# A change to a kernel

A Trainium2 kernel in raw Bass. Each change is traced through the code before it is run; then its result is given, and at the end why.

## The inputs

From the reference program:

~~~python
D_MODEL = 2048
BATCH = 1
SEQ = 256
DEPTH = 1
CHUNK = 64
D_MIX = D_MODEL
NORM_EPS = 1e-6
DSA_WIDTH = D_MIX // 2
DSA_HEAD_DIM = 128
DSA_HEADS = DSA_WIDTH // DSA_HEAD_DIM
IDX_HEADS = 16
IDX_DIM = 64
TOPK_MAX = 256
ROPE_THETA = 10000.0
RWKV_WIDTH = D_MIX - DSA_WIDTH
RWKV_HEAD_DIM = 64
RWKV_HEADS = RWKV_WIDTH // RWKV_HEAD_DIM
DECAY_LORA = 64
AICL_LORA = 64
GATE_LORA = 160
GN_EPS = 64e-5
N_GROUPS = 4
EXPERTS_PER_GROUP = 4
N_EXPERTS = N_GROUPS * EXPERTS_PER_GROUP
TOP_K_IN_GROUP = 2
D_EXPERT = 512
DSA_SPLITS = (DSA_WIDTH, DSA_WIDTH, DSA_WIDTH, IDX_HEADS * IDX_DIM, IDX_DIM, IDX_HEADS)
RWKV_SPLITS = (RWKV_WIDTH, DECAY_LORA, RWKV_WIDTH, RWKV_WIDTH, AICL_LORA, GATE_LORA)
DSA_COLS = sum(DSA_SPLITS)
RWKV_COLS = sum(RWKV_SPLITS)
IN_COLS = DSA_COLS + RWKV_COLS
MIX_WIDTH = D_MODEL // 2
N_BRANCHES = 3
EPS = 1e-6
CHUNK_2 = 128
GM_WIDTH = MIX_WIDTH
GM_GROUP_CH = 128
GM_GROUPS = GM_WIDTH // GM_GROUP_CH
S5_WIDTH = MIX_WIDTH
S5_GROUP_CH = 16
def setup_inputs(seed=0):
    out = dict(first_inputs(seed))
    for name, value in second_inputs(seed + 1).items():
        if name != "x":
            out[name + "_2"] = value
    return out
def setup_inputs(seed=0):
    import zlib
    import numpy as np
    out = dict(_drawn_inputs(seed))
    spreads = {}
    factors = {'q_gain': 6.494,
     'k_gain': 8.0,
     'k_k': 24.227,
     'ln_x_w': 16.124,
     'ln_x_b': 24.054,
     'b_route_group': 8.0,
     'b_route_expert': 29.539,
     'b_gate_2': 7.335,
     'gm_norm_g_2': 43.128,
     's5_lambda_re_2': 64.0,
     's5_lambda_im_2': 50.304,
     's5_log_dt_2': 51.856,
     's5_b_re_2': 64.0,
     's5_b_im_2': 64.0,
     's5_c_re_2': 64.0,
     's5_c_im_2': 64.0,
     's5_b_glu_2': 200.0,
     'g_ffn': 4.439,
     'gm_b_s_2': 19.545,
     's5_w_glu_2': 17.887,
     'norm1_g_2': 4.545,
     's5_d_2': 3.271,
     'norm2_g_2': 8.0}
    for name, (base, spread) in spreads.items():
        noise = np.random.default_rng([zlib.crc32(name.encode()), seed]).standard_normal(out[name].shape)
        drawn = base * np.exp(spread * noise) if base else spread * noise
        out[name] = __import__('jax').numpy.asarray(drawn.astype(out[name].dtype))
    for name, factor in factors.items():
        out[name] = (out[name] * factor).astype(out[name].dtype)
    return out
~~~

## The kernel

This version passes the check below. Parts that the changes do not touch are left out, as marked.

~~~python
from contextlib import ExitStack
import numpy as np
import concourse.bass as bass
from concourse import mybir
F32 = mybir.dt.float32
F32R = mybir.dt.float32r
ALU = mybir.AluOpType
ACT = mybir.ActivationFunctionType
AX_X = mybir.AxisListType.X
P = 128
T = 256
D = 2048
KT = D // P
MIX = D // 2
MT = MIX // P
CH = 64
NCH = T // CH
TT = T // P
IDX_HEADS = 16
# ... lines 20 to 23 left out
UNIT = 2048
RING = 4
WORK = 27600
PIECE = 2 * UNIT
BANKS = 4
S5_TILES = 32
# ... lines 30 to 42 left out
    for before, x in zip(experts, experts[1:]):
        phases += [(*x, "G"), (*before, "D"), (*x, "U")]
    return [(*phase, k) for phase in phases + [(*experts[-1], "D")] for k in range(4)]
def moe_order():
    large, small = moe_phases([(0, j) for j in range(EPG)]), moe_phases(SMALL)
    mean = sum(matmuls(unit[0]) for unit in large + small) / (len(large) + len(small))
    order, done = [], 0
    while small or large:
# ... lines 51 to 55 left out
        order.append((pick or large).pop(0))
# ... lines 57 to 65 left out
def moe_banks():
    taken, turned, place, before = [0] * BANKS, 0, {}, {}
    small = [0]
    def take(key, bank):
        place[key] = bank, taken[bank]
        taken[bank] += 1
# ... lines 72 to 88 left out
            tiles(*x, "T")
# ... lines 90 to 130 left out
for _name, _cols in [("head64", 128), ("perm128", 128), ("perm64", 128), ("up_strict64", CH), ("up_incl64", CH),
                     ("lo_diag16", CH), ("up_diag16", CH), ("lo_in32", CH), ("lo_in64", CH), ("ident64", CH), ("reset", 256),
# ... lines 133 to 138 left out
def constants():
# ... lines 140 to 150 left out
    chunk = lambda a: np.where(i < CH, a, np.roll(a, -CH, axis=1))[:, 0:CH]
# ... lines 152 to 162 left out
    put("reset", (t % CH != 0)[None, :])
# ... lines 164 to 171 left out
HEADS = slice(0, CH), slice(CH, P)
# ... lines 173 to 196 left out
def pairs_in_order(body, ahead):
    order = [(0, name) for names in ahead.values() for name in names]
    for p in range(MT):
        for name in body:
            order.append((p, name))
            if p + 1 < MT:
                order += [(p + 1, n) for n in ahead.get(name, ())]
    return order
# ... lines 205 to 219 stand in the diff
def filling():
    upto = []
    for p in range(MT):
        steps = [step for step in PE_RW if max(step[0] - (step[1] not in PE_BODY), 0) == p]
        share = np.cumsum([FILL_FIRST[name] if not p and not r and name in FILL_FIRST else FILL.get(name, 2)
                           for r, name in steps])
# ... lines 226 to 229 left out
def build(nc, A, out):
    ctx = ExitStack()
    with ctx:
        def sb(name, shape):
            return ctx.enter_context(nc.sbuf_tensor(name, shape, F32))
        def sem(name):
            return ctx.enter_context(nc.semaphore(name))
        V = sb("V", [P, NV])
        RS = sb("RS", [P, T])
        SS, MS, RT = sb("SS", [P, 4, TT, 4]), sb("MS", [P, 4, TT]), sb("RT", [P, 4, TT])
        ORD = ctx.enter_context(nc.sbuf_tensor("ORD", [P, NG], mybir.dt.int32))
# ... lines 241 to 248 stand in the diff
            shapes += [(f"work{i}", [P, n]) for i, n in enumerate(pieces)]
            spaced = []
            for i, shape in enumerate(shapes):
                spaced += [(f"gap{i}", [P, GAPS[i - 1]])] if 1 <= i <= len(GAPS) and GAPS[i - 1] else []
                spaced.append(shape)
            return spaced
        def split_memory(kind, suffix, pieces):
            with ExitStack() as c:
                all_of_them = [(n, c.enter_context(nc.sbuf_tensor(n + suffix, shape, kind))) for n, shape in places(pieces)]
                return [tensor for n, tensor in all_of_them if not n.startswith("gap")]
        def split_places(kind, suffix, pieces):
            with ExitStack() as c:
                all_of_them = [(n, c.enter_context(nc.sbuf_tensor(n + suffix, shape, kind))) for n, shape in places(pieces)]
                return [tensor for n, tensor in all_of_them if not n.startswith("gap")][6:]
# ... lines 263 to 270 stand in the diff
            return C[:, CON[name][0]:CON[name][1]]
        def vec(name, i=0):
            return V[:, VEC[name][0] + i:VEC[name][0] + i + 1]
        taken = [0]
        def area(n, at=None):
            if at is not None:
                taken[0] = at
            a = work[:, taken[0]:taken[0] + n]
            taken[0] += n
            assert taken[0] <= WORK, taken[0]
            return a
        def cube(a, n):
            return a.rearrange("p (a b) -> p a b", a=n)
        def rounded_floats(at, n):
            assert at % PIECE + n <= PIECE
            return work_r[at // PIECE][:, at % PIECE:at % PIECE + n]
        def rounded(at, n):
            return cube(rounded_floats(at, n * T), n)
# ... lines 289 to 306 left out
        AR_ = Steps(sem("rwkv_act"), ACT_RW)
        DR = Steps(sem("rwkv_dve"), DVE_RW)
# ... lines 309 to 326 left out
        r_sq, r_ms, r_rt, r_turn, h_hi, h_lo = ([sem(f"residual{q}_{n}") for q in range(4)] for n in (
# ... lines 328 to 348 left out
        R_, K_, V_ = (area(T) for _ in range(3))
        EW, EA, G_, CS, CP, KK2, RN, PIN, PINV, PPREV, AM, KM, BON = (area(T) for _ in range(13))
        AR = area(2 * T).rearrange("p (tt a n) -> p tt a n", tt=TT, a=2)
        BT_, KT_ = area(T), area(T)
        TOK = cube(area(3 * T), 3 * NCH)
        VTOK_, BTOK, KTOK = (TOK[:, NCH * _s:NCH * _s + NCH, :] for _s in range(3))
        MBK = area(2 * T).rearrange("p (c a n) -> p c a n", c=NCH, a=2)
        MKK = area(2 * T).rearrange("p (c a n) -> p c a n", c=NCH, a=2)
        MAB, DA, EE, FF, DT, D2, D2T, Q_ = (cube(area(4 * CH), 4) for _ in range(8))
        TM, GM = D2T, DT
        ZB = cube(area((NCH - 1) * CH), NCH - 1)
        ZP, W_ = area(CH), area(CH)
        U_ = cube(area(NCH * CH), NCH)
        Y_, YC = area(T), area(T)
        ENDS = area(NCH)
        ARD, BTOKD, KTOKD = (cube(area((NCH - 1) * P), NCH - 1) for _ in range(3))
        MKD, QD = (cube(area(NCH * P), NCH) for _ in range(2))
        YSQ, G_IN = KK2, DA.rearrange("p n a -> p (n a)")
        ONES = KT_[:, 0:P]
# ... lines 368 to 380 left out
        MX, NMX, SUM, RSUM = (area(16) for _ in range(4))
        assert taken[0] <= 6 * PIECE
# ... lines 383 to 392 left out
        def slots(t, low=0):
            return XG[:, t * PIECE + low * UNIT:t * PIECE + low * UNIT + UNIT]
        def gathered(k, low=0):
            return XG[:, :].rearrange("p (t n) -> p t n", t=TILES)[:, 0:TILES - low, low * UNIT + k * P:low * UNIT + k * P + P]
        H_HI, H_LO = rounded(0, KT), rounded(PIECE, KT)
        tok = [rounded_floats(5 * PIECE + q * UNIT, UNIT) for q in range(2)] + [yt_r[:, q * UNIT:q * UNIT + UNIT] for q in range(2)]
        TOK_HI = [a[:, 0:1024].rearrange("p (tt n) -> p tt n", tt=TT) for a in tok]
        TOK_LO = [a[:, 1024:2048].rearrange("p (tt n) -> p tt n", tt=TT) for a in tok]
# ... lines 401 to 406 left out
        W_HI_MOE_AT = 5 * PIECE
        SEL_AT = 6 * PIECE
        SEL = cube(rounded_floats(SEL_AT, TT * TILES * P), TT)
        BACK = cube(rounded_floats(SEL_AT + TT * TILES * P, TILES * T), TILES)
        ROUTE, ROUTE_HI, ROUTE_LO = C[:, 0:432], C_r[:, 512:944], C_r[:, 1024:1456]
# ... lines 412 to 414 left out
        G1, G2, G3, GH, GO = (cube(area(TT * NG), TT) for _ in range(5))
        E1, E2, E3, O0, O1 = (cube(area(TT * NE), TT) for _ in range(5))
        m1, m2, m3, pg, v0, v1, vs, KEY = (area(TT) for _ in range(8))
        SIZE, RANK, BASE, ORDF, TOP = (area(NG) for _ in range(5))
        HOT0 = area(TT)
        CMP = cube(area(NG * NG), NG)
        KEYS, C5 = cube(area(TT * NG), TT), cube(area(TT * (EPG + 1)), TT)
        CW0, CW = cube(area(TT * EPG), TT), cube(area(TILES * EPG), TILES)
        COMB = cube(area(TILES * (EPG + 1)), TILES)
        S5IN = cube(area(MT * T, 0), MT)
        UV = cube(area(2 * MT * T), 2 * MT)
# ... lines 426 to 438 stand in the diff
        lab, cd, cda, rot, xr, tr = (area(n) for n in (2048, 2048, 2048, 2048, 1024, 1024))
        LAB = lab.rearrange("p (c b n) -> p c b n", c=2, b=MT)
        CD, CDA = by_tile(cd), by_tile(cda)
        ROT = rot.rearrange("p (b c n) -> p b c n", b=2, c=2)
        BBD, BBD2 = by_tile(lab), by_tile(rot)
# ... lines 444 to 447 left out
        POW = xt[:, 0:2048].rearrange("p (f c i n) -> p f c i n", f=2, c=2, i=S5_TILES)
        PT2 = xt[:, 2048:4096].rearrange("p (c n) -> p c n", c=2)
        PB = PT2[:, :, :].rearrange("p c n -> p (c n)").rearrange("p (c n) -> p c n", c=4)
        GVT = xt[:, 0:2048].rearrange("p (tt n) -> p tt n", tt=TT)
        AVT = xt[:, 2048:4096].rearrange("p (tt n) -> p tt n", tt=TT)
        SPAT = cube(area(MT * P, gates_at + 28 * T), MT)
        SPAT_B = area(MT * P)
        ZS, LN_, SP_, WW = (cube(area(2 * 384), 2) for _ in range(4))
# ... lines 456 to 462 stand in the diff
        YA_LO, YA_HI = rounded(MT * T, MT), rounded(2 * MT * T, MT)
        YC_LO, YC_HI = rounded(3 * MT * T, MT), rounded(0, MT)
        YB = YT[:, 0:MT, :]
        SQF = SQ[:, :, :].rearrange("p a t -> p (a t)")
        DIAG = RS[:, :].rearrange("p (tt n) -> p tt n", tt=TT)
        PARTS = [(("g_ffn", H_HI, H_LO)), ("norm1", YT_r, HT_r), ("norm2", H2_HI, H2_LO)]
# ... lines 469 to 474 left out
        def wait_bank(eng, use, more=0):
            if use >= BANKS:
                eng.wait_ge(free_bank(use), times_taken(use) + more)
        def wait_taken(eng, use, more=0):
# ... lines 479 to 495 left out
        def high_half(h):
# ... lines 497 to 500 left out
            return rounded_floats(6 * PIECE, UNIT // 2) if h // 2 >= V_UNIT else sq_r
# ... lines 502 to 504 left out
        def half_high(act, h):
# ... lines 506 to 509 left out
            act.activation(high_half(h), ring[:, u % RING, c], ACT.Copy).then_inc(w_hi, 1)
# ... lines 511 to 525 left out
        def weights(u):
            return (ring[:, slot(u), :] if slot(u) < RING else C[:, 0:UNIT] if slot(u) == RING else
                    work[:, (2 + LAST) * PIECE - UNIT:(2 + LAST) * PIECE])
# ... lines 529 to 531 left out
        def split_high(act, u, more=0, first=False):
# ... lines 533 to 535 left out
            for h in range(2):
                c = slice(h * UNIT // 2, (h + 1) * UNIT // 2)
                act.activation(w_high(u)[:, c], weights(u)[:, c], ACT.Copy).then_inc(w_hi, 1)
# ... lines 539 to 544 left out
        def four_high(act, dst, src, q):
            act.activation(dst[:, 4 * q:4 * q + 4, :], src[:, 4 * q:4 * q + 4, :], ACT.Copy).then_inc(x_hi, 1)
        def four_low(dve, dst, src, high, q, n):
            c = slice(4 * q, 4 * q + 4)
            dve.wait_ge(x_hi, n + 1)
            dve.tensor_tensor(dst[:, c, :], src[:, c, :], high[:, c, :].bitcast(F32), ALU.subtract).then_inc(x_lo, 1)
        def turned(q, k):
            return PX[:, k // 2 % 3, k % 2 * T:k % 2 * T + T]
        def tile_high(act, q, k):
            weight, high, _ = PARTS[q]
            act.wait_ge(r_turn[q], k // 2 + 1)
            act.activation(high[:, k, :], turned(q, k), ACT.Copy, scale=vec(weight, k)).then_inc(h_hi[q], 1)
# ... lines 557 to 566 left out
        def _(sp):
# ... lines 568 to 599 left out
        def _(pe):
# ... lines 601 to 692 left out
            def act(p, name):
                pe.wait_ge(AR_.sem, AR_.at(p, name))
            def dve(p, name):
                pe.wait_ge(DR.sem, DR.at(p, name))
            def done(mm, p, name):
                mm.then_inc(PR.sem, PR.step(p, name))
                fill(PE_AT[p, name])
            def low_rank(p):
                if p:
                    dve(p - 1, "z0")
# ... lines 703 to 706 left out
                done(pe.matmul(PX[:, 2, T:2 * T], GUP[:, 1, cols], LO[:, 2, :], start=False, stop=True), p, "lora")
                act(p, "kk2")
                done(pe.matmul(PX[:, 3, T:2 * T], con("head64"), KK2, start=True, stop=True), p, "kks")
            def pair(p):
                dve(p, "bt")
                if p:
                    dve(p - 1, "var")
                act(p, "lora")
                pe.matmul(PX[:, 3, T:2 * T], con("head64"), AM, start=True, stop=True)
                for n in range(3 * NCH):
                    src, c = (V_, BT_, KT_)[n // NCH], n % NCH
                    for hs in HEADS:
# ... lines 719 to 741 stand in the diff
                            o = PX[rows, bank, n * CH:n * CH + CH]
                            r = right[rows, n, :] if right is not None else con("ident64")[rows, :]
                            mm = pe.matmul(o, left[rows, n, :], r, start=True, stop=True)
# ... lines 745 to 765 stand in the diff
                    done(four(1, left, Q_), p, "t" + t)
                    act(p, "t" + t)
                    dve(p, "g" + t)
                    done(four(3 if t == "16" else 2, TM, GM), p, "inv32" if t == "16" else "inv64")
                def outputs(c):
                    tt, cs = c // 2, slice(64 * (c % 2), 64 * (c % 2) + 64)
                    y = PX[:, 3, c * CH:c * CH + CH]
                    if c:
                        for hs in HEADS:
                            pe.matmul(y[hs, :], ZB[hs, c - 1, :], AR[hs, tt, 1, cs], start=True, stop=False,
                                      skip_group_check=True)
                    for hs in HEADS:
                        pe.matmul(y[hs, :], U_[hs, c, :], MBK[hs, c, 1, :], start=(c == 0), stop=False, skip_group_check=True)
                    for hs in HEADS:
                        mm = pe.matmul(y[hs, :], VTOK_[hs, c, :], MKK[hs, c, 1, :], start=False, stop=True,
                                       skip_group_check=True)
                    return mm
                for c in range(NCH):
                    if c == 1 and p + 1 < MT:
                        act(p + 1, "lora")
                    if c == 0:
                        dve(p, "q64")
                        pe.wait_ge(s_blocks, 3 * p + 3)
                    else:
                        dve(p, f"z{c - 1}")
                        pe.matmul(PX[:, 0, 0:CH], ARD[:, c - 1, :], ZB[:, c - 1, :], start=True, stop=False)
                    done(pe.matmul(PX[:, 0, 0:CH], MKD[:, c, :], VTOK_[:, c, :], start=(c == 0), stop=True), p, f"W{c}")
                    if c + 1 == NCH:
# ... lines 794 to 796 left out
                    done(pe.matmul(PX[:, 1, 0:CH], QD[:, c, :], W_, start=True, stop=True), p, f"U{c}")
                    act(p, f"U{c}")
                    if c + 1 < NCH:
                        pe.matmul(PX[:, 2, 0:CH], BTOKD[:, c, :], U_[:, c, :], start=True, stop=False)
                        done(pe.matmul(PX[:, 2, 0:CH], KTOKD[:, c, :], VTOK_[:, c, :], start=False, stop=True), p, f"Z{c}")
# ... lines 802 to 808 left out
                done(pe.matmul(PX[:, 0, 0:T], con("head64"), Y_, start=True, stop=True), p, "gn1")
                act(p, "ysq")
                done(pe.matmul(PX[:, 1, 0:T], con("head64"), YSQ, start=True, stop=True), p, "gn2")
# ... lines 812 to 1250 left out
            def block_of_hidden(i, first=False):
                u, use = U0["mlp"], B0["mlp"]
                for t in range(KT):
                    split_unit(u + t, use + t, H2_HI, H2_LO, more=i * 32, free=i * 6,
# ... lines 1255 to 1264 left out
        def _(act):
# ... lines 1266 to 1273 left out
            for k in range(KT):
                act.wait_ge(s_x[k // 4], 16)
                act.activation(HT_r[:, k, :], X0[:, k, :], ACT.Copy, scale=vec("g_mix", k)).then_inc(x_tiles, 1)
            half_high(act, 2)
            half_high(act, 3)
            act.dma_start(C[:, :], A["constants"]).then_inc(s_con, 16)
# ... lines 1280 to 1282 left out
            act.dma_start(LORA, A["lora"]).then_inc(s_lora, 16)
# ... lines 1284 to 1301 left out
            def mix(what, dst):
                m, u = MIX_ORDER.index(what), P1_AT[what]
                act.wait_ge(free_bank(u), u // BANKS + 1)
                act.activation(dst, MBF[:, m % 3, 0:T], ACT.Copy, scale=vec("mu", MU_COL[what])).then_inc(s_mixed, 1)
# ... lines 1306 to 1324 left out
            def pe(p, name):
                round_ahead(p, name)
                act.wait_ge(PR.sem, PR.at(p, name))
            def dve(p, name):
                act.wait_ge(DR.sem, DR.at(p, name))
            def done(ins, p, name):
                ins.then_inc(AR_.sem, AR_.step(p, name))
# ... lines 1332 to 1334 left out
            def low_rank(p):
                pe(p, "lora")
                act.activation(EW, PX[:, 0, T:2 * T], ACT.Tanh, scale=0.5, bias=HALVED[:, p:p + 1])
                act.activation(EA, PX[:, 1, T:2 * T], ACT.Tanh, scale=0.5, bias=HALVED[:, 8 + p:9 + p])
                done(act.activation(G_IN, PX[:, 2, T:2 * T], ACT.Copy), p, "lora")
# ... lines 1340 to 1343 left out
                done(act.activation(PPREV, CP, ACT.Exp, scale=-DECAY), p, "exps")
            def key_norms(p):
                act.activation(SS[:, 3, 0, 0:1], con("ones")[:, 0:1], ACT.Ln)
                dve(p, "kmax")
                link(act.activation(RN, RN, ACT.Ln))
                done(act.activation(RN, RN, ACT.Exp, scale=-0.5), p, "rn")
            def pair(p):
                ahead = p + 1 < MT
# ... lines 1352 to 1372 stand in the diff
                    pe(p, "t" + t)
                    done(four(TM, 0), p, "t" + t)
                if ahead:
                    mix(("k", p + 1), K_)
                for c in range(NCH):
                    pe(p, f"W{c}")
                    done(act.activation(W_, PX[:, 0, 0:CH], ACT.Copy), p, f"W{c}")
                    pe(p, f"U{c}")
                    done(act.activation(U_[:, c, :], PX[:, 1, 0:CH], ACT.Copy), p, f"U{c}")
# ... lines 1382 to 1390 left out
                done(act.activation(Y_, PX[:, 3, 0:T], ACT.Copy), p, "y")
# ... lines 1392 to 1394 left out
                round_ahead(p, "gn2")
# ... lines 1396 to 1409 left out
            def attention():
# ... lines 1411 to 1429 left out
                def take_v(q):
                    u = V_UNIT + q
                    act.wait_ge(unit_done, u + 1)
                    act.activation(DQ[:, DSA_TILES - LATE + q, :], PG[:, u % BANKS, 0:T],
                                   ACT.Copy).then_inc(free_bank(u), 1)
# ... lines 1435 to 1440 left out
                act.activation(RT[:, 3, :], PX[:, 2, T:T + 64].rearrange("p (tt n) -> p tt n", tt=TT)[:, :, 0], ACT.Copy)
                act.activation(WX, PX[:, 2, 0:T].rearrange("p (tt n) -> p tt n", tt=TT)[:, :, 32:32 + IDX_HEADS],
                               ACT.Copy, scale=IDX_HEADS ** -0.5 * 64 ** -0.5).then_inc(a_v, 1)
                for n in range(TT * IDX_HEADS):
                    keys = (n // IDX_HEADS + 1) * P
# ... lines 1446 to 1448 left out
                    act.activation(RL[:, n % 4, 0:keys], PX[:, n % 4, 0:keys], ACT.Relu).then_inc(a_relu, 1)
# ... lines 1450 to 1452 left out
                for g in range(4):
                    act.wait_ge(a_vt, g + 2)
                    c = 4 * (g % 2) * P
                    act.activation(VTOK[:, g // 2, c:c + 4 * P], PX[:, g % 2, :], ACT.Copy,
                                   scale=RT[:, 3, g // 2:g // 2 + 1]).then_inc(a_v, 1)
                for n in range(17):
                    if n < 16:
                        keys = (n // MT + 1) * P
# ... lines 1461 to 1463 left out
                        act.activation(PR_[:, n % 2, 0:keys], LG[:, n % 2, 0:keys], ACT.Exp, bias=NMX[:, n:n + 1],
                                       accum_out=SUM[:, n:n + 1]).then_inc(a_ex, 1)
                    if n >= 1:
                        m = n - 1
                        keys = (m // MT + 1) * P
# ... lines 1469 to 1471 left out
                        act.activation(PT_[:, m % 2, 0:keys], PX[:, 2, 0:keys], ACT.Copy).then_inc(a_pt, 1)
# ... lines 1473 to 1481 left out
            def tokens_high(q):
                for tt in range(TT):
                    act.activation(TOK_HI[q][:, tt, :], residual(tt, q), ACT.Copy).then_inc(t_hi, 1)
            for t in range(KT):
                if t < KT - 2:
                    split_high(act, U0["wo"] + t + 2)
                if t == 1:
                    act.wait_ge(s_route_in, 16)
                    act.activation(ROUTE_HI, ROUTE, ACT.Copy).then_inc(s_route_hi, 1)
# ... lines 1491 to 1503 left out
            act.activation(LGS[0:32, :], PX[0:32, 3, 0:T], ACT.Copy).then_inc(s_lgs, 1)
# ... lines 1505 to 1510 left out
            for k in range(KT):
                act.wait_ge(g_out, k + 1)
                act.activation(gathered(k), expert_bank("gather", k)[:, 0:TILES * P].rearrange("p (t n) -> p t n", t=TILES),
                               ACT.Copy, scale=vec("g_ffn", k)).then_inc(g_hi, 1)
                if k in (5, 11):
                    split_high(act, U0["moe"] + k // 11, first=True)
            def after_unit(n):
                r, j, what, part = MOE_ORDER[n]
                if n == 2:
                    for m in range(2):
                        act.wait_ge(s_back_t, m + 1)
                        act.activation(BACK[:, 2 * m:2 * m + 2 - m, :],
                                       PX[:, m, 0:(2 - m) * T].rearrange("p (a t) -> p a t", t=T),
                                       ACT.Copy).then_inc(s_back_in, 1)
                if r == LAST and what in "GU" and part == 3:
# ... lines 1526 to 1528 left out
                    act.activation(FOLD, expert_bank(r, j, what, 0)[HALF:P, :], ACT.Copy).then_inc(s_small, 1)
# ... lines 1530 to 1546 left out
                if n in TURNED_AT:
                    x = TURNED_AT[n]
                    for i in range(expert_tiles(x[0])):
                        act.wait_ge(s_ht, TURNED_BEFORE[x] + i + 1)
                        if x[0] == LAST:
                            act.activation(HE_BOTH[:, :, 0:HALF], cube(expert_bank(*x, "T", i), 4)[:, :, 0:HALF],
                                           ACT.Copy).then_inc(he_hi, 1)
                            continue
                        act.activation(HE_HI[x[0] > 0][:, i, :], expert_bank(*x, "T", i), ACT.Copy).then_inc(he_hi, 1)
                if what == "D" and r and j == EPG - 1:
                    act.wait_ge(unit_done, U0["moe"] + n + 1)
                    act.activation(slots(r - 1)[:, part * 512:part * 512 + 512], PX[:, part, :], ACT.Copy) \
# ... lines 1559 to 1572 left out
            act.dma_start(S5B, A["s5_b"].rearrange("p (c i n) -> p c i n", c=2, i=S5_TILES)).then_inc(c_par, 16)
            act.dma_start(S5C, A["s5_c"].rearrange("p (c i n) -> p c i n", c=2, i=S5_TILES)).then_inc(c_par, 16)
# ... lines 1575 to 1577 left out
            for n in range(48):
# ... lines 1579 to 1581 left out
                dst = S5IN[:, n, :] if n < 8 else UV[:, n - 8, :] if n < 24 else QKV[:, n - 24, :]
                act.activation(dst, PG[:, use % BANKS, 0:T], ACT.Gelu_apprx_tanh if 8 <= n < 24 else ACT.Copy) \
# ... lines 1584 to 1589 left out
                if n == 8:
                    act.wait_ge(c_par, 32)
                    act.wait_ge(c_zero, 1)
                    for c in range(2):
                        for h in range(2):
                            act.activation(CD[64 * h:64 * h + 64, c, :, 16 * h:16 * h + 16],
                                           S5C[64 * h:64 * h + 64, c, :, :], ACT.Copy,
                                           scale=(1.0, -1.0)[c]).then_inc(c_cd, 1)
                if n in (12, 15):
                    act.wait_ge(c_turn, 1 if n == 12 else 3)
                    for q in range(4):
                        act.activation((LB if n == 12 else LAB)[:, q // 2, 4 * (q % 2):4 * (q % 2) + 4, :],
                                       PX[:, q, :].rearrange("p (m n) -> p m n", m=4), ACT.Copy).then_inc(c_lb, 1)
                if n == 14:
                    act.wait_ge(c_turn, 2)
                    act.activation(CBT, PX[:, 3, 0:T].rearrange("p (b n) -> p b n", b=MT), ACT.Copy).then_inc(c_lb, 1)
# ... lines 1606 to 1609 left out
            def gate_event(g):
# ... lines 1611 to 1618 left out
                elif g in (3, 4):
                    for q in range(4):
                        act.wait_ge(g_t, 4 * (g - 3) + q + 1)
                        dst = (GVT, AVT)[g - 3]
                        act.activation(dst[:, q // 2, 4 * P * (q % 2):4 * P * (q % 2) + 4 * P], PX[:, q, :],
                                       ACT.Copy).then_inc(g_tt, 1)
                for h in range(MT):
                    if g == HEAD_AT[h]:
# ... lines 1627 to 1630 left out
                        link(act.activation(z, PX[:, 0, 0:384], ACT.Copy, scale=P ** -0.5))
# ... lines 1632 to 1687 left out
            def hidden_high(i, t):
                wait_taken(act, B0["mlp"] + t, i * 6)
                act.activation(HID_HI[:, t, :], HID[:, t, :], ACT.Copy).then_inc(hid_hi, 1)
# ... lines 1691 to 1712 left out
            for n in range(4):
# ... lines 1714 to 1716 left out
                act.activation(OUT[:, 0, n * 512:n * 512 + 512], FIN[:, 0, n * 512:n * 512 + 512], ACT.Copy,
                               scale=RT[:, 3, 0:1]).then_inc(s_scaled[0], 1)
        @block.vector
        def _(dve):
# ... lines 1721 to 1784 left out
            def mix(what, dst):
                m, c = MIX_ORDER.index(what), MU_COL[what]
                dve.wait_ge(s_mixed, m + 1)
                return dve.scalar_tensor_tensor(dst, MBF[:, m % 3, 1:T + 1], ONEMU[:, c:c + 1], dst, ALU.mult, ALU.add)
# ... lines 1789 to 1820 left out
            def pe(p, name):
                while halves_used[0] < len(HALF_END) and HALF_END[halves_used[0]] + 1 < PE_AT[p, name]:
                    follow(halves_used[0])
                    halves_used[0] += 1
                dve.wait_ge(PR.sem, PR.at(p, name))
            def act(p, name):
                dve.wait_ge(AR_.sem, AR_.at(p, name))
            def done(ins, p, name):
                ins.then_inc(DR.sem, DR.step(p, name))
# ... lines 1830 to 1833 left out
            def sums(p):
                pe(p, "kks")
                done(dve.tensor_scalar(RN, PX[:, 3, T:2 * T], 1e-24, None, ALU.max), p, "kmax")
                act(p, "lora")
# ... lines 1838 to 1845 left out
            def scaled_keys(p):
# ... lines 1847 to 1850 left out
                dve.tensor_tensor(BT_, EA, PINV, ALU.mult)
                done(dve.tensor_tensor(KT_, KM, PINV, ALU.mult), p, "bt")
            a3 = lambda a: a.rearrange("p (tt n) -> p tt n", tt=TT)
            def scaled_queries(p):
                act(p, "exps")
                dve.scalar_tensor_tensor(AR[:, :, 0, :], a3(RN), -1.0, a3(PPREV), ALU.mult, ALU.mult)
                dve.tensor_copy(ENDS, PIN.rearrange("p (c n) -> p c n", c=NCH)[:, :, CH - 1])
                done(dve.tensor_tensor(AR[:, :, 1, :], a3(R_), a3(PIN), ALU.mult), p, "ar")
            def pair(p):
                ahead = p + 1 < MT
                pe(p, "tok")
# ... lines 1862 to 1896 stand in the diff
                    pe(p, "t" + t)
                    done(dve.tensor_copy(GM, bank(1)), p, "g" + t)
                    pe(p, "inv" + nxt)
                    if nxt == "32":
                        done(dve.tensor_tensor(Q_, Q_, bank(b), ALU.add), p, "q32")
# ... lines 1902 to 1904 left out
                    for h, hs in enumerate(HEADS):
                        ins = dve.tensor_tensor(QD[hs, :, h * CH:h * CH + CH], Q_[hs], bank(b)[hs], ALU.add)
                    done(ins, p, "q64")
                if ahead:
                    done(mix(("k", p + 1), K_), p + 1, "kmix")
                for c in range(NCH - 1):
# ... lines 1911 to 1916 left out
                    if c:
                        ins = dve.scalar_tensor_tensor(new, PX[:, 2, 0:CH], end, ZP, ALU.mult, ALU.add)
                    else:
                        ins = dve.tensor_scalar(new, PX[:, 2, 0:CH], end, None, ALU.mult)
# ... lines 1921 to 1932 left out
                pe(p, "gn1")
                done(dve.scalar_tensor_tensor(YC, PX[:, 0, 0:T], -1.0 / 64, Y_, ALU.mult, ALU.add), p, "yc")
                pe(p, "gn2")
# ... lines 1936 to 1951 left out
            def attention():
# ... lines 1953 to 1979 left out
                for tt in range(TT):
                    keys = (tt + 1) * P
                    sc = ISC[:, tt, 0:keys]
                    for h in range(IDX_HEADS):
# ... lines 1984 to 1986 left out
                        if h == 0:
                            dve.tensor_scalar(sc, RL[:, n % 4, 0:keys], w, None, ALU.mult).then_inc(a_acc, 1)
                        else:
                            dve.scalar_tensor_tensor(sc, RL[:, n % 4, 0:keys], w, sc, ALU.mult, ALU.add) \
# ... lines 1991 to 1994 left out
                    link(dve.memset(ISC[0:CH, tt, keys - CH:keys], NEG))
# ... lines 1996 to 1998 left out
                    dve.tensor_scalar(BIAS[:, tt, 0:keys], sc, -2.0e38, NEG, ALU.is_gt, ALU.mult).then_inc(a_bias, 1)
                dve.wait_ge(a_bias, 2)
                for n in range(18):
                    if n < 16:
                        tt = n // MT
                        keys = (tt + 1) * P
# ... lines 2005 to 2007 left out
                        link(dve.tensor_tensor_reduce(LG[:, n % 2, 0:keys], PX[:, n % 2, 0:keys], BIAS[:, tt, 0:keys],
                                                      P ** -0.5, -3.0e38, ALU.add, ALU.max, MX[:, n:n + 1]))
                        dve.tensor_scalar(NMX[:, n:n + 1], MX[:, n:n + 1], -1.0, None, ALU.mult).then_inc(a_l, 1)
                    if 1 <= n < 17:
                        m = n - 1
                        keys = (m // MT + 1) * P
                        dve.wait_ge(a_ex, m + 1)
                        link(dve.reciprocal(RSUM[:, m:m + 1], SUM[:, m:m + 1]))
                        dve.tensor_scalar(PR_[:, m % 2, 0:keys], PR_[:, m % 2, 0:keys], RSUM[:, m:m + 1], None,
# ... lines 2017 to 2054 left out
            def router():
# ... lines 2056 to 2060 left out
                b = lambda a, n: a.rearrange("p (t o) -> p t o", o=1).to_broadcast([P, TT, n])
                br = V[:, VEC["b_route"][0]:VEC["b_route"][1]]
                rank = lambda n: con("rank")[:, 0:n].rearrange("p (o n) -> p o n", o=1).to_broadcast([P, TT, n])
# ... lines 2064 to 2077 left out
                for t in range(TT):
                    ins = dve.tensor_tensor(E1[:, t, :].rearrange("p (g e) -> p g e", g=NG),
                                            LGT[:, t, NG:20].rearrange("p (g e) -> p g e", g=NG),
                                            GO[:, t, :].rearrange("p (g o) -> p g o", o=1)
                                            .to_broadcast([P, NG, EPG]), ALU.add)
# ... lines 2083 to 2086 left out
                inner = lambda a: a.rearrange("p (o n) -> p o n", o=1).to_broadcast([P, NG, NG])
                outer = lambda a: a.rearrange("p (n o) -> p n o", o=1).to_broadcast([P, NG, NG])
# ... lines 2089 to 2100 left out
                do(dve.scalar_tensor_tensor(KEYS, BASE.rearrange("p (o n) -> p o n", o=1).to_broadcast([P, TT, NG]),
# ... lines 2102 to 2178 left out
                            dve.tensor_tensor(HE_BOTH[:, :, HALF:P], cube(expert_bank(*x, "T", i), 4)[:, :, 0:HALF],
                                              HE_BOTH[:, :, 0:HALF].bitcast(F32), ALU.subtract) \
                               .then_inc(expert_free(*x, "T", i), 1)
                            continue
                        dve.tensor_tensor(HE_LO[x[0] > 0][:, i, :], expert_bank(*x, "T", i),
                                          HE_HI[x[0] > 0][:, i, :].bitcast(F32), ALU.subtract) \
# ... lines 2185 to 2257 left out
            def s5_input_matrix(kr, ki, matrix):
# ... lines 2259 to 2268 left out
                for h in range(2):
                    hs, cs = slice(64 * h, 64 * h + 64), slice(16 * h, 16 * h + 16)
# ... lines 2271 to 2273 left out
            def s5_output_matrix():
# ... lines 2275 to 2282 left out
                for h in range(2):
                    hs, cs = slice(64 * h, 64 * h + 64), slice(16 * h, 16 * h + 16)
# ... lines 2285 to 2354 left out
            def gate_event(g):
# ... lines 2356 to 2364 left out
                if g == 2:
                    dve.wait_ge(g_in, 32)
                    dve.tensor_scalar(NEGM, con("up_strict"), -NEG, NEG, ALU.mult, ALU.add)
                    dve.tensor_tensor(SPAT, SPAT, con("up_incl").rearrange("p (o n) -> p o n", o=1)
                                      .to_broadcast([P, MT, P]), ALU.mult).then_inc(g_in, 1)
# ... lines 2370 to 2380 left out
                for h in range(MT):
# ... lines 2382 to 2386 left out
                    if g == HEAD_AT[h] + 2:
# ... lines 2388 to 2391 left out
                        dve.tensor_tensor(diag(w), diag(w), two(NEGM), ALU.add).then_inc(b_w, 1)
# ... lines 2393 to 2483 left out
        def _(pool):
# ... lines 2485 to 2487 left out
            for p in range(MT):
                pool.wait_ge(DR.sem, DR.at(p, "ar"))
# ... lines 2490 to 2494 left out
                pool.wait_ge(AR_.sem, AR_.at(p, "tok"))
# ... lines 2496 to 2500 left out
                pool.wait_ge(DR.sem, DR.at(p, "mk"))
# ... lines 2502 to 2519 left out
            ar, ai, sr, si, tmp = PW
# ... lines 2521 to 2579 left out
def lay_out(x):
# ... lines 2581 to 2604 left out
    mr, mdw, mk, mv, mda, mdg = (mu[a:b] for a, b in zip(e2[:-1], e2[1:]))
# ... lines 2606 to 2646 left out
~~~

## The check

Each version is built for the chip and then run in the instruction-level simulator with its race detector on. The run must end, and the outputs must be finite and agree with the reference within bounds. A version can fail by a data race, a semaphore race, a deadlock, NaN or inf, wrong values, a read of memory that it has not written, or a refusal by the build. The simulator fills memory that was never written with NaN and refuses most reads of bytes that still belong to an earlier tile.

## Change 1, to the kernel above

~~~diff
--- before.py
+++ after.py
@@ -205,15 +205,15 @@
 PE_BODY = ["tok", "sco", "ksco", "sq2", "sq4", "sq8", "inv16", "t16", "inv32", "t32", "inv64"] \
     + [f"{s}{c}" for c in range(NCH) for s in "WUZ"] + ["gn1", "gn2"]
 PE_RW = pairs_in_order(PE_BODY, {"Z0": ("lora", "kks")})
-ACT_RW = pairs_in_order(["tok", "g", "mab", "d2", "d4", "d8", "t16", "t32"]
+ACT_RW = pairs_in_order(["tok", "mab", "g", "d2", "d4", "d8", "t16", "t32"]
                         + [f"{s}{c}" for c in range(NCH) for s in "WU"] + ["y", "ysq", "grs"],
                         {"U0": ("kk2", "lora"), "U1": ("exps",), "U2": ("rn",)})
-DVE_RW = pairs_in_order(["bon", "mb", "dq", "mk", "d2t", "q1", "q2", "q16", "g16", "q32", "g32", "q64", "z0", "z1", "z2",
+DVE_RW = pairs_in_order(["bon", "mb", "dq", "d2t", "mk", "q1", "q2", "q16", "g16", "q32", "g32", "q64", "z0", "z1", "z2",
                          "yc", "var", "out"],
                         {"q64": ("kmix",), "z0": ("kmax", "cum"), "z1": ("rk",), "z2": ("bt", "ar")})
 PE_AT = {step: n for n, step in enumerate(PE_RW)}
 FILL_UNITS = 6
-FILL = {"tok": 4, "sco": 3, "sq4": 3, "Z2": 4, "gn1": 3, "gn2": 3, "lora": 2, "kks": 2}
+FILL = {"tok": 0, "sco": 7, "ksco": 0, "sq2": 4, "sq4": 3, "Z2": 4, "gn1": 3, "gn2": 3, "lora": 2, "kks": 2}
 FILL.update({f"{s}{c}": 1 for s in "WU" for c in range(NCH)})
 FILL["W3"] = 0
 FILL_FIRST = {"lora": 5, "kks": 14}
@@ -241,8 +241,8 @@
         HALVED = sb("HALVED", [P, 16])
         ONEMU = sb("ONEMU", [P, 27])
         ONEKA = sb("ONEKA", [P, 8])
-        sb("gap", [P, 8])
-        GAPS = (208, 0, 0, 48, 0, 176)
+        sb("gap", [P, 56])
+        GAPS = (208, 0, 0, 48, 0, 128)
         def places(pieces):
             shapes = [("ring", [P, RING, UNIT]), ("HT", [P, KT, T]), ("YT", [P, KT, T]), ("XT", [P, KT, T]),
                       ("C", [P, NC]), ("SQ", [P, 4, T])]
@@ -263,8 +263,6 @@
         ring, HT, YT, XT, C, SQ, work = split_memory(F32, "", [WORK])
         ring_r, HT_r, YT_r, XT_r, C_r, SQ_r, *work_r = split_memory(F32R, "_r", [PIECE] * (WORK // PIECE) + [WORK % PIECE])
         _, XG = split_places(F32R, "_tokens", [2 * PIECE, TILES * PIECE])
-        H2_REST = 208
-        _, H2_LO_, H2_HI_ = split_places(F32R, "_hidden", [4 * PIECE + H2_REST, PIECE, PIECE])
         PG = ctx.enter_context(nc.psum_tensor("PG", [P, BANKS, 512], F32))
         PX = ctx.enter_context(nc.psum_tensor("PX", [P, 4, 512], F32))
         def con(name):
@@ -426,13 +424,13 @@
         QKV = cube(area(3 * MT * T), 3 * MT)
         gates_at = taken[0]
         GT = cube(area(3 * KT * T), 3 * KT)
-        NEGM = area(P)
-        PW = [area(S5_TILES) for _ in range(4)]
+        area(48)
         W_HI2_AT = taken[0]
         area(UNIT)
         (S_DT, S_TH, S_LR, S_N, S_R, S_MAG, S_SIN, S_COS, S_ABR, S_ABI, S_DEN, S_KR, S_KI, S_A, S_B,
          S_LAR, S_MAG2, S_KR2, S_KI2) = (area(S5_TILES) for _ in range(19))
-        PW.append(area(S5_TILES))
+        PW = [area(S5_TILES) for _ in range(5)]
+        NEGM = area(P)
         area(0, gates_at)
         LB = area(2 * MT * P).rearrange("p (c b n) -> p c b n", c=2, b=MT)
         by_tile = lambda a: a.rearrange("p (c i n) -> p c i n", c=2, i=S5_TILES)
@@ -456,7 +454,7 @@
         M_HI = rounded(gates_at, KT)
         HID = cube(area(KT * T, gates_at), KT)
         HID_LO, HID_HI = rounded(gates_at, KT), HT_r
-        H2_LO, H2_HI = (cube(a, KT) for a in (H2_LO_, H2_HI_))
+        H2_HI, H2_LO = rounded(gates_at + 2 * KT * T, KT), rounded(gates_at + KT * T, KT)
         GFIN, FIN = area(D, 0), cube(area(TT * D), TT)
         OUT = yt.rearrange("p (tt n) -> p tt n", tt=TT)
         S5_HI = rounded(4 * MT * T, MT)
@@ -719,23 +717,22 @@
                         mm = pe.matmul(PX[hs, n // 8, n % 8 * CH:n % 8 * CH + CH], src[hs, c * CH:c * CH + CH],
                                        con("ident64")[hs, :], start=True, stop=True)
                 done(mm, p, "tok")
-                act(p, "tok")
-                dve(p, "bon")
-                def scores(keys):
+                def scores(keys, bank):
                     for c in range(NCH):
                         cs = slice(64 * (c % 2), 64 * (c % 2) + 64)
                         for hs in HEADS:
-                            o = PX[hs, 2 + c // 2, P * (c % 2):P * (c % 2) + P].rearrange("p (a n) -> p a n", a=2)
+                            o = PX[hs, bank, P * c:P * c + P].rearrange("p (a n) -> p a n", a=2)
                             mm = pe.matmul(o, keys[hs, c * CH:c * CH + CH], AR[hs, c // 2, :, cs], start=True, stop=True)
                     return mm
+                dve(p, "ar")
                 for c in range(NCH):
                     cs = slice(64 * (c % 2), 64 * (c % 2) + 64)
                     for hs in HEADS:
-                        pe.matmul(PX[hs, c // 2, CH * (c % 2):CH * (c % 2) + CH], AR[hs, c // 2, 0, cs],
+                        pe.matmul(PX[hs, 1, T + CH * c:T + CH * c + CH], AR[hs, c // 2, 0, cs],
                                   BT_[hs, c * CH:c * CH + CH], start=True, stop=True)
-                done(scores(BT_), p, "sco")
-                dve(p, "mb")
-                done(scores(KT_), p, "ksco")
+                done(scores(BT_, 2), p, "sco")
+                act(p, "tok")
+                done(scores(KT_, 0), p, "ksco")
                 def four(bank, left, right):
                     for n in range(NCH):
                         for rows in HEADS:
@@ -745,21 +742,21 @@
                     return mm
                 act(p, "mab")
                 dve(p, "dq")
-                four(0, DT, DA)
-                done(four(1, DA, DT), p, "sq2")
+                dve(p, "bon")
+                four(3, DT, DA)
+                done(four(2, DA, DT), p, "sq2")
                 act(p, "d2")
                 dve(p, "d2t")
-                four(0, D2T, D2)
-                four(1, D2, D2T)
-                dve(p, "mk")
-                done(four(2, D2, Q_), p, "sq4")
+                four(1, D2T, D2)
+                four(2, D2, D2T)
+                done(four(3, D2, Q_), p, "sq4")
                 act(p, "d4")
                 dve(p, "q1")
-                four(0, DT, DA)
-                done(four(3, DA, Q_), p, "sq8")
+                four(1, DT, DA)
+                done(four(2, DA, Q_), p, "sq8")
                 act(p, "d8")
                 dve(p, "q2")
-                done(four(2, D2, Q_), p, "inv16")
+                done(four(3, D2, Q_), p, "inv16")
                 for t, left in (("16", EE), ("32", FF)):
                     dve(p, "q" + t)
                     four(0, Q_, None)
@@ -1352,21 +1349,20 @@
                 pe(p, "tok")
                 act.activation(TOK[:, 0:8, :], PX[:, 0, :].rearrange("p (n a) -> p n a", n=8), ACT.Copy)
                 done(act.activation(TOK[:, 8:12, :], PX[:, 1, 0:T].rearrange("p (n a) -> p n a", n=4), ACT.Copy), p, "tok")
+                pe(p, "sco")
+                done(act.activation(MAB, PX[:, 1, T:2 * T].rearrange("p (n a) -> p n a", n=4), ACT.Copy), p, "mab")
                 if p:
                     dve(p - 1, "out")
                 done(act.activation(G_, G_IN, ACT.Copy), p, "g")
-                pe(p, "sco")
-                act.activation(MAB[:, 0:2, :], PX[:, 0, 0:P].rearrange("p (n a) -> p n a", n=2), ACT.Copy)
-                done(act.activation(MAB[:, 2:4, :], PX[:, 1, 0:P].rearrange("p (n a) -> p n a", n=2), ACT.Copy), p, "mab")
                 def four(dst, bank):
                     return act.activation(dst, PX[:, bank, 0:T].rearrange("p (n a) -> p n a", n=4), ACT.Copy)
                 pe(p, "sq2")
-                done(four(D2, 0), p, "d2")
+                done(four(D2, 3), p, "d2")
                 pe(p, "sq4")
-                four(DA, 0)
-                done(four(DT, 1), p, "d4")
+                four(DA, 1)
+                done(four(DT, 2), p, "d4")
                 pe(p, "sq8")
-                done(four(D2, 0), p, "d8")
+                done(four(D2, 1), p, "d8")
                 if ahead:
                     mix(("r", p + 1), R_)
                 for t in ("16", "32"):
@@ -1862,35 +1858,30 @@
                 done(dve.tensor_tensor(BON, PX[:, 3, T:2 * T], V_, ALU.mult), p, "bon")
                 pe(p, "sco")
                 c0 = CON["up_strict64"][0]
-                m4 = C[:, c0:c0 + 2 * CH].rearrange("p (o n) -> p o n", o=1).to_broadcast([P, TT, 2 * CH])
-                for g in range(2):
-                    ins = dve.tensor_tensor(MBK[:, 2 * g:2 * g + 2, :, :].rearrange("p c a n -> p c (a n)"),
-                                            PX[:, 2 + g, 0:T].rearrange("p (c n) -> p c n", c=2), m4, ALU.mult)
-                done(ins, p, "mb")
+                m4 = C[:, c0:c0 + 2 * CH].rearrange("p (o n) -> p o n", o=1).to_broadcast([P, NCH, 2 * CH])
+                masked = lambda dst, bank: dve.tensor_tensor(dst.rearrange("p c a n -> p c (a n)"),
+                                                             PX[:, bank, :].rearrange("p (c n) -> p c n", c=NCH), m4, ALU.mult)
+                done(masked(MBK, 2), p, "mb")
                 me(p, "mb")
                 bc = lambda name: con(name).rearrange("p (o n) -> p o n", o=1).to_broadcast([P, 4, CH])
                 link(dve.tensor_tensor(DT, MBK[:, :, 0, :], bc("up_diag16"), ALU.mult))
                 act(p, "mab")
                 done(dve.tensor_tensor(DA, MAB, bc("lo_diag16"), ALU.mult), p, "dq")
                 dve.tensor_tensor(Q_, DT, bc("ident64"), ALU.add)
-                pe(p, "ksco")
-                for g in range(2):
-                    ins = dve.tensor_tensor(MKK[:, 2 * g:2 * g + 2, :, :].rearrange("p c a n -> p c (a n)"),
-                                            PX[:, 2 + g, 0:T].rearrange("p (c n) -> p c n", c=2), m4, ALU.mult)
-                done(ins, p, "mk")
                 bank = lambda b: PX[:, b, 0:T].rearrange("p (n a) -> p n a", n=4)
                 pe(p, "sq2")
-                done(dve.tensor_copy(D2T, bank(1)), p, "d2t")
+                done(dve.tensor_copy(D2T, bank(2)), p, "d2t")
+                done(masked(MKK, 0), p, "mk")
                 dve.tensor_tensor(EE, MAB, bc("lo_in32"), ALU.mult)
                 pe(p, "sq4")
-                done(dve.tensor_tensor(Q_, Q_, bank(2), ALU.add), p, "q1")
+                done(dve.tensor_tensor(Q_, Q_, bank(3), ALU.add), p, "q1")
                 dve.tensor_tensor(FF, MAB, bc("lo_in64"), ALU.mult)
                 pe(p, "sq8")
                 me(p, "q1")
-                done(dve.tensor_tensor(Q_, Q_, bank(3), ALU.add), p, "q2")
+                done(dve.tensor_tensor(Q_, Q_, bank(2), ALU.add), p, "q2")
                 pe(p, "inv16")
                 me(p, "q2")
-                done(dve.tensor_tensor(Q_, Q_, bank(2), ALU.add), p, "q16")
+                done(dve.tensor_tensor(Q_, Q_, bank(3), ALU.add), p, "q16")
                 if ahead:
                     mix(("r", p + 1), R_)
                 for t, b, nxt in (("16", 3, "32"), ("32", 2, "64")):
~~~

### Trace

1. The hunks in order.
- Step lists: ACT_RW moves "mab" before "g". DVE_RW moves "mk" after "d2t". FILL changes for tok, sco, ksco and sq2.
- Layout: `gap` goes from 8 to 56 and the last GAPS entry from 176 to 128. The `_hidden` tensors are removed.
- Work areas: `area(48)` replaces NEGM plus four PW areas, which now follow the S_* areas.
- H2_HI and H2_LO become `rounded(...)` views.
- PE pair: the `act tok` and `dve bon` waits move. MAB products go to bank 1 columns 256 to 511, BT scores to bank 2 and KT scores to bank 0. The squarings change banks.
- ACT pair: mab is evacuated before g, from bank 1, and d2, d4 and d8 read new banks.
- DVE pair: masks cover a whole bank, mk comes after d2t, and the q steps read new banks.

2. Step lists against the streams. ACT now signals tok, mab, g, d2, and the new list says the same. DVE signals bon, mb, dq, d2t, mk, q1, which also matches. For PE the order tok, sco, ksco, sq2 is unchanged. The counts that `at` returns therefore match the issue order. One change in meaning is that a wait on "mab" formerly covered "g" and now does not.

3. Layout arithmetic. The gap grows by 48 floats and the last GAPS entry shrinks by 48, so the sum is unchanged. In work, gates_at = 8·256 + 16·256 + 24·256 = 12288 = 3·4096. GT ends at 24576, and `area(48)` puts W_HI2_AT at 24624. The offset within its piece is 48, and 48 + 2048 ≤ 4096. Then come 19·32 = 608, 160 and 128, ending at 27568, below 27600. H2_LO starts at 16384 and H2_HI at 20480. Both are piece multiples, so the assertion in `rounded_floats` holds. H2_HI ends at 24576, before W_HI2. The users of H2 and its neighbours are largely left out, so only the non-overlap of these areas is shown.

4. Does the new PE order write a bank that is still being read? Tok puts twelve 64-column blocks per half into bank 0 columns 0 to 511 and bank 1 columns 0 to 255. ACT, after `pe(p, "tok")`, reads `PX[:, 0, :]` and then `PX[:, 1, 0:T]`. PE no longer waits for that. After tok it has `dve(p, "ar")`, then writes `PX[hs, 1, T + CH * c:...]`. The tok fill is now 0.
For p = 0, "ar" comes from `scaled_queries`, and DVE_RW places it ahead of "bon" for every pair, so it says nothing about ACT's tok copy. The columns differ (0 to 255 against 256 to 511), but bank and quadrants are the same. The Trainium skill's PSUM page states that a TensorE write and a ScalarE read of one bank and quadrant collide even at disjoint columns. `act(p, "tok")` now stands only before ksco, after the bank 1 writes. Nothing orders the two.

5. Is bank 2 safe for the BT scores? DVE "bon" reads bank 3 columns 256 to 511, and bank 2 has no reader among the printed tok-stage lines. PE waits on bon before `four(3, DT, DA)`. Bank 0 is written by ksco after act tok, so ACT's bank 0 read has closed.

6. Squarings.
- sq2 writes banks 3 and 2: bon frees bank 3, and dq, which follows mb, frees bank 2.
- sq4 writes banks 1, 2 and 3 after ACT d2 and DVE d2t. Bank 1's MAB read closed at mab, bank 2's D2T read at d2t, and bank 3's D2 read at d2.
- sq8 writes banks 1 and 2 after d4, which reads both. q1 closes bank 3.
- inv16 writes bank 3 after q2, which follows q1's bank 3 read.
- mk reads bank 0. The next bank 0 write, `four(0, Q_, None)`, waits on q16, after mk in DVE order.
- t16 writes bank 1 after d8.
These places close.

7. Moved mk: DVE reads bank 0 after `pe(p, "sq2")`, which counts beyond ksco, so the data is ready. The pool still waits on DR.at(p, "mk"), whose position is computed from the new list. This closes.

8. Does moving g after mab expose its source? The alias line is `YSQ, G_IN = KK2, DA.rearrange("p n a -> p (n a)")`, so G_IN occupies all 256 floats of DA. ACT writes G_IN in `low_rank(p)`, and must copy it out by `act.activation(G_, G_IN, ACT.Copy)` before DA is reused. The reuse is on DVE: `act(p, "mab")` followed by `dve.tensor_tensor(DA, MAB, bc("lo_diag16"), ALU.mult)`.

9. Pair 0: ACT issues tok, mab (increment), then g, which reads DA. With p = 0 there is no wait between mab and g. DVE, once mb and the DT product are finished, is released by mab's increment and writes DA while g is reading or about to read it. Among the waits DVE passes here are `pe(p, "sco")`, `me(p, "mb")`, the link on the DT product and mab's count, none of which includes g.

10. Pair 1: after mab, ACT additionally meets `dve(p - 1, "out")`. That concerns an earlier DVE step and may delay g, but does not hold DVE's DA write back. Pair 7 behaves the same way. If DVE wins, G_ takes masked MAB values in place of the gate, which would be finite but wrong. Either way the read and write of DA are unordered.

11. Could another semaphore close it? The link chain on DVE orders DVE against itself. PE's `act(p, "mab")` before sq2 also now counts mab only. PE's `act(p, "d2")` for sq4 covers g, but long after the dq write. The suspicion stands.

12. Weighing. On every schedule the ordering is missing in two places in pair 0: PE's bank 1 write against ACT's tok read, and DVE's DA write against ACT's G_IN read. Both are unordered accesses, and the bank 1 one comes first. A race detector should stop there, before any comparison of values. The forecast is a data race.

Verdict before the run: it fails with a data race (chance of passing: 3 in 100).

### Result

The version failed with a data race.

~~~text
PsumBankConflict: PSUM bank conflict (core 0): Activation READ(PX) and the earlier PE WRITE(PX) both use PSUM bank 5, partitions 0-31, and nothing orders them: the earlier instruction is PE instruction #404 and engine Activation is only synchronized with PE instructions through #397.
Prior Instruction I-2190 :  PE Matmult out=[dt.float32@PX_set+960:[[2048, 64], [1, 64]]] in=[dt.float32@work0_set+17859:[[27600, 64], [1, 64]], dt.float32@work0_set+17475:[[27600, 64], [1, 64]]] start_tensor_calc=True stop_tensor_calc=True tile_size=(64, 64) tile_position=(0, 0) 
Current Instruction I-23763 : ACT Activation out=[dt.float32@work0_set+18691:[[27600, 128], [1, 256]]] in=[dt.float32@PX_set+512:[[2048, 128], [1, 256]], 0, 1, 0] func=ActivationFunctionType.Copy  update:S[rwkv_act]++1
~~~

## Trying a fix

Step 4 found this fault. PE #404 is the MAB product for `c = 3` on the low half: PX+960 is bank 1, column 448; #397 is tok's last matmul. ACT's PX+512 read is its second tok copy. Step 9's DA race needs mending too: DVE must wait for "g".

~~~diff
--- before.py
+++ after.py
@@ -726,11 +726,12 @@
                     return mm
                 dve(p, "ar")
+                scores(BT_, 2)
+                act(p, "tok")
                 for c in range(NCH):
                     cs = slice(64 * (c % 2), 64 * (c % 2) + 64)
                     for hs in HEADS:
-                        pe.matmul(PX[hs, 1, T + CH * c:T + CH * c + CH], AR[hs, c // 2, 0, cs],
-                                  BT_[hs, c * CH:c * CH + CH], start=True, stop=True)
-                done(scores(BT_, 2), p, "sco")
-                act(p, "tok")
+                        mm = pe.matmul(PX[hs, 1, T + CH * c:T + CH * c + CH], AR[hs, c // 2, 0, cs],
+                                       BT_[hs, c * CH:c * CH + CH], start=True, stop=True)
+                done(mm, p, "sco")
                 done(scores(KT_, 0), p, "ksco")
                 def four(bank, left, right):
@@ -1866,5 +1867,5 @@
                 bc = lambda name: con(name).rearrange("p (o n) -> p o n", o=1).to_broadcast([P, 4, CH])
                 link(dve.tensor_tensor(DT, MBK[:, :, 0, :], bc("up_diag16"), ALU.mult))
-                act(p, "mab")
+                act(p, "g")
                 done(dve.tensor_tensor(DA, MAB, bc("lo_diag16"), ALU.mult), p, "dq")
                 dve.tensor_tensor(Q_, DT, bc("ident64"), ALU.add)
~~~

PE now writes bank 1 only after both tok copies, while the bank 2 scores still need no such wait. "sco" stays one increment, on the last product, so counts hold. DVE's wait on "g" also covers "mab"; "g" waits only for the previous pair's "out", already ahead in DVE order, so no cycle appears. The risk left is in the moved work areas and fill counts, whose users are largely left out. A pass is likelier than not. Chance of passing: 77 in 100.

The patched version passed the check.

The pass confirms that both patched orderings satisfy the check; the patched version was not run on a chip. Waiting for `act(p, "tok")` before the MAB products cures the bank fault and keeps `scores(BT_, 2)` ahead of that wait. It gives up the overlap of those products with the tok copies. The "g" hunk closes the DA order in the code, but no run tested it alone; "dq" can no longer overlap the gate's copy.

## Why change 1 failed

The deciding rule is on the Trainium skill's PSUM page: a TensorE write and a ScalarE read of one bank and quadrant must be ordered even at disjoint columns. Before the change, `act(p, "tok")` stood ahead of every matmul of "sco".

On a chip, when the two overlap, `PSUM_COLLISION` is raised and the reader mostly gets wrong data. Whether they would overlap in time was not run.

The trace in hindsight. Step 4 decided it before the run, naming the engines, the bank and the missing wait. Step 3 leaves the users of H2 open because most of those lines are left out.

The second fault, in steps 8 to 11, was never reported by a run, since the first failure stopped at the bank conflict and the patch mended both. The code bears it out: `G_IN` is DA, and the old list put "g" before "mab", so the wait on "mab" covered the gate's copy. The patched version's pass also fits the closings in steps 5, 6 and 7, as far as the simulator goes.

To carry over. When a change packs a matmul's output into free columns of a PSUM bank, or moves a wait past such a matmul, check that every other engine's access to that bank and quadrant is ordered with it. When a signalled step is moved ahead of another, check which reads and writes its count used to cover, through aliases too.
